# A change to a kernel

A Trainium2 kernel in raw Bass. Each change is traced through the code before it is run; then its result is given, and at the end why.

## The inputs

From the reference program:

~~~python
D_MODEL = 1024
BATCH = 1
SEQ = 512
DEPTH = 1
DEC_BATCH = 8
DEC_SEQ = 1
PAST_LEN = 4096
PAGE_SIZE = 128
PLE_DIM = 256
N_HEADS = 16
QK_NOPE = 64
QK_ROPE = 32
V_HEAD = 64
Q_LORA = 384
KV_LORA = 256
ROPE_THETA = 10000.0
ATTN_SCALE = (QK_NOPE + QK_ROPE) ** -0.5
Q_BLOCK = 128
C_CONV = 512
CONV_WIDTH = 31
CONV_STATE = CONV_WIDTH - 1
N_GROUPS = 4
EXPERTS_PER_GROUP = 8
N_EXPERTS = N_GROUPS * EXPERTS_PER_GROUP
TOP_K = 2
D_EXPERT = 256
MOE_BLOCK = 128
DN_ALPHA = (2 * DEPTH) ** 0.25
DN_BETA = (8 * DEPTH) ** -0.25
LN_EPS = 1e-5
RMS_EPS = 1e-6
NEG_INF = -1e30
OFF_KV = Q_LORA
OFF_KR = OFF_KV + KV_LORA
OFF_CONV = OFF_KR + QK_ROPE
OFF_GA = OFF_CONV + 2 * C_CONV
OFF_GB = OFF_GA + D_MODEL
D_IN = OFF_GB + D_MODEL
IN_OFFSETS = (OFF_KV, OFF_KR, OFF_CONV, OFF_GA, OFF_GB)
kernel_name = "hybrid_conv_mla_hiermoe_deepnorm_step"
~~~

The reference program's inputs, by name, type and shape:

~~~text
x_prompt: float32 [1, 512, 1024]
x_sample: float32 [8, 1, 1024]
cache_ckv: float32 [1, 320, 128, 256]
cache_krope: float32 [1, 320, 128, 32]
state_conv: float32 [1, 8, 30, 512]
page_table: int32 [8, 32]
p_prompt: float32 [1, 1, 512, 256]
p_sample: float32 [1, 8, 1, 256]
w_in: float32 [1, 1024, 3744]
q_norm_g: float32 [1, 384]
w_uq: float32 [1, 384, 1536]
kv_norm_g: float32 [1, 256]
w_uk: float32 [1, 256, 16, 64]
w_uv: float32 [1, 256, 16, 64]
w_o_attn: float32 [1, 1024, 1024]
w_dw: float32 [1, 31, 512]
b_dw: float32 [1, 512]
conv_ln_g: float32 [1, 512]
conv_ln_b: float32 [1, 512]
w_pw2: float32 [1, 512, 1024]
w_out: float32 [1, 1024, 1024]
ln1_g: float32 [1, 1024]
ln1_b: float32 [1, 1024]
w_group: float32 [1, 1024, 4]
w_router: float32 [1, 1024, 32]
w_gate: float32 [1, 32, 1024, 256]
w_up: float32 [1, 32, 1024, 256]
w_down: float32 [1, 32, 256, 1024]
ln2_g: float32 [1, 1024]
ln2_b: float32 [1, 1024]
w_ple_gate: float32 [1, 1024, 1024]
w_ple_proj: float32 [1, 256, 1024]
ple_norm_g: float32 [1, 1024]
~~~

## The kernel

This version passes the check below. Parts that the changes do not touch are left out, as marked.

~~~python
from contextlib import ExitStack
import numpy as np
import concourse.bass as bass
from concourse import mybir
F32 = mybir.dt.float32
I32 = mybir.dt.int32
U32 = mybir.dt.uint32
ALU = mybir.AluOpType
ACT = mybir.ActivationFunctionType
AX = mybir.AxisListType
P = 128
D = 1024
NPR = 512
NS = 8
T = NPR + NS
TH = T // 2
KD = D // P
QL, KVL, ROPE, NOPE, VH = 384, 256, 32, 64, 64
# ... lines 19 to 28 left out
PAGE, NPAGES = 128, 32
# ... lines 30 to 33 left out
NEXP, NGRP, EPG, DE = 32, 4, 8, 256
CAP = 64
EPAIRS = NEXP // 2
LOAD_ORDER = [0, 1, 2, 5, 6, 3, 7, 8, 9, 4, 10, 11, 12, 13, 14, 15]
SECOND = {3: EPAIRS, 4: EPAIRS + 1}
PASS = [(b, k) for k, w in enumerate(LOAD_ORDER) for b in (w, SECOND.get(w)) if b is not None]
NPASS = len(PASS)
LAST_USE = {k: i for i, (b, k) in enumerate(PASS)}
OVB = 2 * T // CAP
FIXED, TWICE = 6, 4
# ... lines 44 to 46 left out
EW1 = KD * 2 * DE
EW = EW1 + 2 * D
TILES = 5
ROWS = [P, P, P, P, NS]
ORDER = [4, 3, 2, 1, 0]
ORDER2 = [0, 4, 1, 2, 3]
# ... lines 53 to 61 left out
    kind, j = UNITS[i]
# ... lines 63 to 71 left out
    kind, h = UNITS[q // 2][0], q % 2
# ... lines 73 to 88 left out
N_INI = 8
N_NRM = 4 + 5 + 3
# ... lines 91 to 97 stand in the diff
SCALE = float((NOPE + ROPE) ** -0.5)
ALPHA = float(2.0 ** 0.25)
LN_EPS, RMS_EPS = 1e-5, 1e-6
BIG = 3.0e38
# ... lines 102 to 108 left out
assert CTHR - CXG == KD * P
CGID = CTHR + 8
CEID = CGID + 32
CTWO = CEID + CAP
# ... lines 113 to 119 stand in the diff
VL2G = VDW + KC * CW
VL2B = VL2G + KD
# ... lines 122 to 124 left out
A_MIX = 0
# ... lines 126 to 166 left out
A_WBIG = A_EXT
A_LN = A_WBIG + 8192
A_RT = A_LN + 2048
A_X1 = A_RT + 2048
A_RW = A_X1 + TILES * D
A_X1T = A_RW + 288
A_W0 = A_X1T + 1024
# ... lines 174 to 179 stand in the diff
A_HTS = A_HS + 512
assert A_HTS + 256 <= A_OT
A_Y = A_W1 + 2 * EW
A_PLT = A_Y + 2048
A_GT = A_PLT + 2 * T
assert A_GT + P <= A_EXT
A_WPP = A_Y
A_PG = A_X1T
# ... lines 188 to 198 left out
PLG1, PLG2 = 3, 6
# ... lines 200 to 210 left out
def decoder_layer(nc, a, o):
    ctx = ExitStack()
    with ctx:
        def sb(name, shape, dt=F32):
            return ctx.enter_context(nc.sbuf_tensor(name, shape, dt))
        def sem(name):
            return ctx.enter_context(nc.semaphore(name))
        arena = sb("arena", [P, ARENA])
        ps = ctx.enter_context(nc.psum_tensor("ps", [P, 8, 512], F32))
        def at(off, n):
            return arena[:, off:off + n]
        con = sb("con", [P, NCON])
        vec = sb("vec", [P, NVEC])
        pages = sb("pages", [1, NS * NPAGES], I32)
# ... lines 225 to 238 left out
        mixT = at(A_MIX, KD * T).rearrange("p (k t) -> p k t", k=KD)
# ... lines 240 to 284 left out
        wbig = at(A_WBIG, KD * D).rearrange("p (k n) -> p k n", k=KD)
        wpp = at(A_WPP, 2 * D).rearrange("p (k n) -> p k n", k=2)
        x1 = at(A_X1, TILES * D).rearrange("p (t n) -> p t n", t=TILES)
        lnr = at(A_LN, 2 * D).rearrange("p (t n) -> p t n", t=2)
# ... lines 289 to 292 left out
        bst = sb("bst", [P, 2, 6])
# ... lines 294 to 306 left out
        ms, ms2, pos, ef, gx, gg = (by_tile(n) for n in (32, 32, 32, 2, 4, 4))
# ... lines 308 to 314 stand in the diff
        slotr, slotb = (route(2 * TILES).rearrange("p (k t) -> p k t", k=2) for _ in range(2))
        slotx = route(4 * TILES, U32).rearrange("p (x k t) -> p x k t", x=2, k=2)
        idf, idm = (route(NPB + 2) for _ in range(2))
        assert rt[0] <= A_X1
        inrow = at(A_XGT, 2 * TILES * CAP).rearrange("p (k t r) -> p k t r", k=2, t=TILES)
        inblk = at(A_XGT + 2 * TILES * CAP, 2 * TILES * SLOTS // CAP).rearrange("p (k t b) -> p k t b", k=2, t=TILES)
        assert A_XGT + 2 * TILES * (CAP + SLOTS // CAP) <= A_OT
        gates = sb("gates", [P, 2, TILES])
# ... lines 323 to 334 stand in the diff
        sgE = at(A_HS, 256)
# ... lines 336 to 339 left out
        pgr = at(A_PG, D)
# ... lines 341 to 353 left out
        pz = at(A_PZ, D)
# ... lines 355 to 360 stand in the diff
        s_w1 = [sem("s_w1" + x) for x in "abcd"]
        s_wq = sem("s_wq")
# ... lines 363 to 398 left out
        s_pw = [sem("s_pwa"), sem("s_pwb")]
        s_rw = [sem("s_rwa"), sem("s_rwb")]
# ... lines 401 to 422 left out
        s_wo = [sem("s_woa"), sem("s_wob")]
        s_b = sem("s_b")
        s_bt = sem("s_bt")
        s_mt = sem("s_mt")
# ... lines 427 to 432 stand in the diff
        s_fe = sem("s_fe")
        s_fl = sem("s_fl")
        s_x1 = [sem(f"s_x1{t}") for t in range(TILES)]
        s_r = sem("s_r")
# ... lines 437 to 441 left out
        s_wx = [sem(f"s_w{q}") for q in range(3)]
        s_wd = [sem(f"s_d{q}") for q in range(3)]
        s_plw = sem("s_plw")
        s_plg = [sem("s_plga"), sem("s_plgb")]
        s_pp = sem("s_pp")
        s_ppe = sem("s_ppe")
# ... lines 448 to 469 left out
        s_fr = sem("s_fr")
# ... lines 471 to 476 stand in the diff
                self.xt = sem(n + "xt")
# ... lines 478 to 490 left out
        OV_SLOT, OV_LOADS = 0, sum(k % 3 == 0 for k in range(EPAIRS))
# ... lines 492 to 507 left out
        def _(sp):
            for q in range(4):
                sp.dma_start(xT[:, X_AT[q]:X_AT[q + 1]], a["xT"][:, X_AT[q]:X_AT[q + 1]]).then_inc(s_x[q], 16)
            sp.wait_ge(s_x[1], 16)
# ... lines 512 to 516 left out
            sp.dma_start(pages[:], a["pages"]).then_inc(s_con, 16)
            sp.dma_start(exs[:], a["state"]).then_inc(s_con, 16)
            sp.dma_start(wuq[:], a["wuq"]).then_inc(s_wq, 16)
            sp.dma_start(ukt[:], a["ukt"]).then_inc(s_wq, 16)
# ... lines 521 to 542 left out
            for s in range(2):
                sp.dma_start(pw[:, s], a["wpair"][s]).then_inc(s_pw[s], 16)
                sp.dma_start(wr[:, s], a["wrope"][s]).then_inc(s_rw[s], 16)
            for p in range(2, PAIRS):
                sp.wait_ge(s_gv, p - 1)
                sp.dma_start(pw[:, p % 2], a["wpair"][p]).then_inc(s_pw[p % 2], 16)
                if p in (2, 4):
                    sp.wait_ge(s_gr, p // 2)
                    sp.dma_start(wr[:, p // 2 - 1], a["wrope"][p // 2 + 1]).then_inc(s_rw[p // 2 - 1], 16)
            sp.dma_start(wo[0], a["wo"][0]).then_inc(s_wo[0], 16)
            sp.wait_ge(s_gv, PAIRS)
            sp.wait_ge(s_pw[0], 16 * PAIRS // 2)
            sp.wait_ge(s_pw[1], 16 * PAIRS // 2)
            sp.dma_start(wo[1], a["wo"][1]).then_inc(s_wo[1], 16)
# ... lines 557 to 559 left out
            sp.dma_start(wbig[:, 0:2], a["w_out"][:, 0:2]).then_inc(s_wb, 16)
            sp.wait_ge(s_o, PAIRS)
            sp.dma_start(rw[:], a["w_rt"]).then_inc(s_wb, 16)
            with sp.Fori(1, KD // 2) as i:
                for s in range(2):
                    sp.wait_ge(s_b, 2 * i + s - 1)
                    sp.dma_start(wo[s], a["wo"][bass.ds(2 * i + s, 1)].rearrange("a p k m -> (a p) k m")
                                 ).then_inc(s_wo[s], 16)
                sp.dma_start(wbig[:, bass.ds(2 * i, 2)], a["w_out"][:, bass.ds(2 * i, 2)]).then_inc(s_wb, 16)
            sp.dma_start(x1[:, 0:4], a["x"][0:NPR].rearrange("(t p) n -> p t n", p=P)).then_inc(s_wb, 16)
            sp.dma_start(x1[0:NS, 4], a["x"][NPR:T]).then_inc(s_wb, 16)
            sp.dma_start(lnr[:], a["lnrows"][:, 0:2]).then_inc(s_wb, 16)
            def expert_weights(s, x, e, down):
                lo, hi, done = (EW1, EW, s_wd) if down else (0, EW1, s_wx)
# ... lines 574 to 576 left out
            for down in range(2):
                for x in range(2):
                    expert_weights(0, x, x, down)
            sp.wait_ge(s_mt, KD)
            sp.dma_start(wpp[:], a["w_plp"]).then_inc(s_plw, 16)
            sp.dma_start(plT[:], a["plT"]).then_inc(s_plw, 16)
            for down in range(2):
                for x in range(2):
# ... lines 585 to 591 stand in the diff
                store_x1(u)
            sp.wait_ge(s_f, TILES)
            for down in range(2):
# ... lines 595 to 604 stand in the diff
                if k <= 4:
                    for q in range(4):
                        lo, hi = EW1 // 4 * q, EW1 // 4 * (q + 1)
# ... lines 608 to 611 left out
                        for x in range(2):
                            sp.dma_start(wx[k % 3][:, x, lo:hi], a["wexp"][bass.ds(e[x], 1), :, lo:hi].rearrange("a p n -> (a p) n")
                                         ).then_inc((s_half, s_qw)[k - 3] if q else s_wx[k % 3], 16)
                elif k < EPAIRS - 1:
                    for x in range(2):
                        expert_weights(k % 3, x, e[x], 0)
# ... lines 618 to 635 stand in the diff
                sp.dma_start(gd[k * T:k * T + NPR].rearrange("(t p) o -> t (p o)", p=P), gT[g0:g0 + TILES - 1]).then_inc(s_zf, 16)
                sp.dma_start(gd[k * T + NPR:(k + 1) * T].rearrange("(t p) o -> t (p o)", t=1), gT[g0 + TILES - 1:g0 + TILES, 0:NS]
                             ).then_inc(s_zf, 16)
            for k in range(3, EPAIRS):
                early = k + 1 < EPAIRS and LAST_USE[k - 2] == LAST_USE[k - 3] + 1
# ... lines 641 to 645 left out
            def load_x(u):
                t = ORDER2[u]
                sp.dma_start(fx[0:ROWS[t], t], x1d[t * P:t * P + ROWS[t]]).then_inc(s_yl[u], 16)
            def load_results(u):
                t = ORDER2[u]
                n = ROWS[t]
                for k in range(2):
                    sp.dma_start(yl[t][0:n, k], ybd[k * T + t * P:k * T + t * P + n]).then_inc(s_yl[u], 16)
            def load_gate(k):
                sp.dma_start(plg[k], a["w_plg"][:, k]).then_inc(s_half if k >= PLG2 else s_plg[k >= PLG1], 16)
            sp.wait_ge(m.y, LAST_USE[EPAIRS - 3] + 1)
# ... lines 657 to 664 left out
            for k in range(2):
                sp.dma_start(ln2r[:, k], a["lnrows"][:, 2 + k]).then_inc(s_plw, 16)
            sp.wait_ge(m.y, LAST_USE[EPAIRS - 2] + 1)
# ... lines 668 to 671 left out
            sp.wait_ge(s_r, R_STEPS)
            blocks = sp.value_load(ovi[0:1, 16:17], min_val=0, max_val=OVB)
            def weights(p, s, i):
                sp.wait_ge(m.y, p)
                sp.sem_inc(s_own, 1)
                for x in range(2):
                    e = sp.value_load(ovi[0:1, bass.ds(2 * (p - NPASS) + x, 1)], min_val=0, max_val=NEXP - 1)
                    for down in range(2):
                        expert_weights(OV_SLOT, x, e, down)
            overflow(sp, blocks, weights)
            sp.wait_ge(s_ovd, 1)
            for x in range(2):
                sp.wait_ge(s_yw[x], 16 * NPASS // 2)
            load_results(1)
# ... lines 686 to 694 stand in the diff
                    sp.wait_ge(s_fy, u + h + 1)
                    sp.dma_start(o["y"][t * P:t * P + ROWS[t], part], yo[0:ROWS[t], u % 2, part]).then_inc(s_yo[u % 2], 16)
# ... lines 697 to 700 left out
        def _(pe):
# ... lines 702 to 708 left out
            def unit(i, half):
# ... lines 710 to 751 left out
                else:
                    for k in range(KD // 2 * half, KD // 2 * (half + 1)):
                        if i == 0 and k in X_AT:
                            pe.wait_ge(s_x[X_AT.index(k)], 16)
                        if i == 0 and k == 2:
                            pe.wait_ge(s_half, 16)
# ... lines 758 to 782 left out
            def query_latent():
# ... lines 784 to 786 left out
                for i in range(4):
                    for j in range(4):
                        half, e = j // 2, 4 * (j % 2) + i
# ... lines 790 to 897 left out
            def scores(p, s, x):
                hh = 2 * p + x
# ... lines 900 to 915 left out
            def turn(p, s, x):
                hh = 2 * p + x
# ... lines 918 to 1038 left out
            def b_block(j, s, n):
                pe.wait_ge(s_wo[s], 16 * n)
# ... lines 1041 to 1053 left out
            def turn_x1(u):
                n = ROWS[ORDER[u]]
                if u < TILES - 1:
                    pe.wait_ge(s_fd, FD * (u + 1))
                if u >= 1:
# ... lines 1059 to 1065 stand in the diff
                        y.then_inc(s_fx, 1)
            def logits_x1(u):
                n = ROWS[ORDER[u]]
                if u < TILES - 1:
                    pe.wait_ge(s_fe, 3 * u + 2)
                if u >= 2:
                    pe.wait_ge(s_r, LOGITS_READ[u])
# ... lines 1073 to 1080 left out
            def turn_logits(u):
# ... lines 1082 to 1091 left out
            narrow(0, lambda k: mixT[:, k, NPR:T], lambda k: wbig[:, k], mixed).then_inc(s_f, 1)
            for u in range(1, TILES):
                t, b = ORDER[u], 2 * (u % 2)
                if u == 2:
# ... lines 1096 to 1109 stand in the diff
                n = ROWS[t]
                if 0 not in halves:
                    pass
                elif u == 0:
                    pe.wait_ge(s_plw, 32)
                    pe.wait_ge(s_fd, FD * 3 + 1)
                elif u == 1:
                    pe.wait_ge(s_fd, FD * 4 + 1)
                else:
                    pe.wait_ge(s_ppe, u - 1)
# ... lines 1120 to 1126 left out
            pe.wait_ge(s_r, R_EARLY)
# ... lines 1128 to 1136 left out
            pe.wait_ge(s_r, R_RANK)
# ... lines 1138 to 1153 left out
            def rows_in(p, xs, gathered):
                pe.wait_ge(s_xg[xs], gathered)
                if not (isinstance(p, int) and p == 0):
                    pe.wait_ge(m.xa, p)
                    pe.wait_ge(m.xd, p)
# ... lines 1159 to 1165 stand in the diff
                for k in range(KD):
                    if isinstance(p, int) and p == LAST_USE[3] and k == KD // 4:
                        pe.wait_ge(s_half, 16 + 96)
# ... lines 1169 to 1178 stand in the diff
            def turn_h(p):
                pe.wait_ge(m.hs, p + 1)
# ... lines 1181 to 1183 left out
            def down(p, slot, loaded):
                pe.wait_ge(m.he, p + 1)
                if not (isinstance(p, int) and p == 0):
                    pe.wait_ge(m.ya, p)
                    pe.wait_ge(m.yd, p)
                pe.wait_ge(s_wd[slot], loaded)
                for c in range(2):
                    for h in range(2):
# ... lines 1192 to 1198 stand in the diff
            rows_in(0, 0, 16)
            pe.wait_ge(s_ppe, TILES)
            for p, (b, k) in enumerate(PASS):
                if p == 2:
# ... lines 1203 to 1209 stand in the diff
                    pe.wait_ge(s_r, R_STEPS)
# ... lines 1211 to 1217 stand in the diff
                    turn_h(p)
            def direct(i):
# ... lines 1220 to 1224 left out
                        y.then_inc(s_dp, 1)
            pe.wait_ge(s_hot, 4 * DIRECT)
# ... lines 1227 to 1238 stand in the diff
                down(p, OV_SLOT, loaded)
                pe.wait_ge(m.ya, p + 1)
                pe.wait_ge(m.yd, p + 1)
                pe.wait_ge(s_hot, N_HOT + 5 * (p - NPASS) + 4)
# ... lines 1243 to 1245 left out
                pe.wait_ge(s_hot, N_HOT + 5 * (p - NPASS) + 5)
# ... lines 1247 to 1262 left out
            for u, t in enumerate(ORDER2):
# ... lines 1264 to 1271 left out
                elif u < TILES - 1:
                    for k in range(KD):
                        if u == 0:
                            pe.wait_ge(s_hc, k + 1)
# ... lines 1276 to 1282 stand in the diff
                            turn_x2(u + 1)
# ... lines 1284 to 1296 left out
        def _(act):
# ... lines 1298 to 1310 left out
            act.dma_start(w1[:, 0, 2:KD], a["w1"][0, :, 2:KD]).then_inc(s_half, 16)
            act.wait_ge(s_x[0], 16)
            block_in(1)
            act.wait_ge(s_x[2], 16)
# ... lines 1315 to 1390 left out
            def soft(p, x):
                hh = 2 * p + x
                for n, i in enumerate((0, 2, 1, 3)):
                    act.wait_ge(s_mx, 4 * hh + n + 1)
                    nc.scalar.mul(nb[:, x, i:i + 1], mx[:, x, i:i + 1], -SCALE).then_inc(s_nb, 1)
                    act.wait_ge(s_nb, 4 * hh + n + 1)
                    q = prob[:, x, POFF[i]:POFF[i] + (i + 1) * P]
                    av(q, q, ACT.Exp, bias=nb[:, x, i:i + 1], scale=SCALE, accum_out=rs[:, x, i:i + 1]).then_inc(s_ex, 1)
            def out_p(p, x):
                hh = 2 * p + x
                if p > 0:
                    act.wait_ge(s_o, p)
                for n, (bank, i) in enumerate(((7, 1), (6, 3))):
                    act.wait_ge(s_tp, 3 * hh + n + 2)
# ... lines 1405 to 1450 left out
            def logits_out(u):
                n = ROWS[ORDER[u]]
                act.wait_ge(s_fl, 2 * u + 1)
                av(lT[0:36, 0:n], ps[0:36, 6 + u % 2, 0:n], ACT.Copy).then_inc(s_fe, 1)
            act.wait_ge(s_f, 1)
            for j in range(4):
# ... lines 1457 to 1463 stand in the diff
                    logits_out(w)
            def ple_out(u):
                t, b = ORDER[u], 2 - 2 * (u % 2)
                n = ROWS[t]
# ... lines 1468 to 1470 left out
                if u == 0:
                    for h in range(2):
                        y = av(x1[0:n, t, 512 * h:512 * (h + 1)], ps[32 * h:32 * h + n, b, :], ACT.Copy)
# ... lines 1474 to 1488 stand in the diff
            def gate(p):
                act.wait_ge(m.h, p + 1)
                av(sgE, ps[:, 2, 0:DE], ACT.Silu).then_inc(m.sg, 1)
            def rows_out(p, s, stored):
                act.wait_ge(m.y, p + 1)
                if stored is not None:
# ... lines 1495 to 1500 stand in the diff
                gate(p)
                if p == 0:
                    act.wait_ge(s_r, R_STEPS)
# ... lines 1504 to 1506 left out
                if p + 2 < NPASS:
# ... lines 1508 to 1581 left out
        def _(dve):
# ... lines 1583 to 1766 left out
            def masks(p, x):
                hh = 2 * p + x
# ... lines 1769 to 1777 left out
            def scale(p, x):
                hh = 2 * p + x
# ... lines 1780 to 1785 left out
            def out_p(p, x):
                hh = 2 * p + x
# ... lines 1788 to 1794 left out
            def own():
                last = negm[:].rearrange("p (r g) -> p r g", r=2)[:, :, 7]
# ... lines 1797 to 1866 left out
            def norm(n, x, stats_sem, base, root_sem, root_n, g, b):
                for hh in range(2):
                    v.bn_stats(bst[0:n, hh], x[:, hh * 512:(hh + 1) * 512]).then_inc(stats_sem, 1)
                dve.wait_ge(stats_sem, base + 2)
                v.bn_aggr(mv[0:n], bst[0:n].rearrange("p h s -> p (h s)")).then_inc(stats_sem, 1)
                dve.wait_ge(stats_sem, base + 3)
                v.scalar_tensor_tensor(out=x, in0=x, scalar=mv[0:n, 0:1], in1=g[0:n], op0=ALU.subtract,
                                       op1=ALU.mult).then_inc(stats_sem, 1)
                dve.wait_ge(root_sem, root_n)
                v.reciprocal(rstd[0:n, 1:2], rstd[0:n, 0:1]).then_inc(stats_sem, 1)
                dve.wait_ge(stats_sem, base + 5)
                v.scalar_tensor_tensor(out=x, in0=x, scalar=rstd[0:n, 1:2], in1=b[0:n], op0=ALU.mult,
                                       op1=ALU.add).then_inc(stats_sem, 1)
            def logits(u):
# ... lines 1881 to 1883 left out
                v.tensor_copy(L[0:n, t, 0:4], ps[0:n, 6 + u % 2, P:P + 4]).then_inc(s_r, 1)
                v.tensor_copy(L[0:n, t, 8:40], ps[0:n, 6 + u % 2, P + 4:P + 36]).then_inc(s_r, 1)
            v.memset(L, 0.0).then_inc(s_ini, 1)
            dve.wait_ge(s_ini, N_INI + 1)
            v.memset(L[:, :, 4:8], -BIG).then_inc(s_ini, 1)
# ... lines 1889 to 1896 left out
            def step(ins):
                ins.then_inc(s_r, 1)
                count[0] += 1
                dve.wait_ge(s_r, count[0])
            def logits_in(u):
                logits(u)
                count[0] += 2
                dve.wait_ge(s_r, count[0])
            def choices(lo, hi):
# ... lines 1906 to 1933 left out
                if lo == 0:
                    dve.wait_ge(s_rp, 1)
                step(v.tensor_tensor(ohs[:, r], oh[:, 0, r], oh[:, 1, r], ALU.add))
            assert ORDER == list(range(TILES))[::-1]
            for u, t in enumerate(ORDER):
# ... lines 1939 to 1944 stand in the diff
                v.scalar_tensor_tensor(out=x, in0=x, scalar=ALPHA,
# ... lines 1946 to 1953 stand in the diff
                if u == 2:
                    choices(3, 5)
                    logits_in(2)
                if u == 3:
                    assert count[0] == LOGITS_READ[4], count
                    choices(2, 3)
                    logits_in(3)
# ... lines 1961 to 1973 stand in the diff
            dve.wait_ge(s_fx, TILES + 1)
            dve.wait_ge(s_fl, 2 * (TILES - 1) - 1)
            for k in range(4, KD):
# ... lines 1977 to 1983 stand in the diff
            assert count[0] == R_RANK, count
            eid = con[:, CEID:CEID + NEXP]
# ... lines 1986 to 1988 left out
            v.tensor_tensor(two, cnt, con[:, CTWO:CTWO + NEXP], ALU.is_gt)
# ... lines 1990 to 2025 left out
            dve.wait_ge(s_f, TILES)
            io = con[:, CROW:CROW + CAP].unsqueeze(1).to_broadcast([P, 2 * TILES, CAP])
            v.tensor_tensor(inrow.rearrange("p k t r -> p (k t) r"), io,
                            slotr.rearrange("p k t -> p (k t)").unsqueeze(2).to_broadcast([P, 2 * TILES, CAP]),
                            ALU.is_equal).then_inc(s_rt2, 1)
            for k in range(2):
                for t in range(TILES):
                    v.tensor_scalar(inblk[:, k, t], con[:, CEID:CEID + SLOTS // CAP], slotb[:, k, t:t + 1],
                                    con[:, CTOK + TILES * k + t:CTOK + TILES * k + t + 1], ALU.is_equal,
                                    ALU.mult).then_inc(s_rb, 1)
            dve.wait_ge(s_rp, 3)
# ... lines 2037 to 2047 stand in the diff
                v.tensor_copy(xgT[s][:, 4:8], ps[:, 1, :].rearrange("p (k n) -> p k n", k=4)).then_inc(m.xd, 1)
# ... lines 2049 to 2052 left out
            step(v.tensor_tensor(ovc, oend[0:1].unsqueeze(1).to_broadcast([1, 16, 32]),
# ... lines 2054 to 2079 left out
            def one_hot(out, i, col, done):
# ... lines 2081 to 2083 left out
                v.tensor_scalar(tok2[:, i], con[:, CEID:CEID + 2], -float(CAP), tok[:, i:i + 1], ALU.mult, ALU.add).then_inc(s_hot, 1)
                dve.wait_ge(s_hot, done + 2)
                v.tensor_tensor(o3, con[:, CEID:CEID + CAP].unsqueeze(1).to_broadcast([P, 2, CAP]),
                                tok2[:, i].unsqueeze(2).to_broadcast([P, 2, CAP]), ALU.is_equal).then_inc(s_hot, 1)
# ... lines 2088 to 2098 left out
            for p in range(NPASS):
                hidden(p)
                if p == 0:
# ... lines 2102 to 2104 left out
                    v.tensor_copy(gT[0:2 * TILES], ps[0:2 * TILES, 5, 0:P]).then_inc(s_r, 1)
# ... lines 2106 to 2117 left out
            def extra(p, s, i):
# ... lines 2119 to 2122 left out
                dve.wait_ge(m.ic, 3 * (p - NPASS + 1))
                dve.wait_ge(s_gs, 16 * (DIRECT + p - NPASS + 1))
                one_hot(ohot, DIRECT, idc[:, 4:5], N_HOT + 5 * (p - NPASS))
                dve.wait_ge(s_yl[0], 48)
                dve.wait_ge(s_dp, 2 + p - NPASS + 1)
                v.tensor_tensor(fx[:, 0], fx[:, 0], ps[:, 6:8, :].rearrange("p h n -> p (h n)"), ALU.add).then_inc(s_hot, 1)
                dve.wait_ge(s_hot, N_HOT + 5 * (p - NPASS) + 5)
# ... lines 2130 to 2137 left out
            def front(u):
# ... lines 2139 to 2141 left out
                if u == 0:
                    for hh in range(2):
                        v.bn_stats(bst[:, hh], x[:, hh * 512:(hh + 1) * 512]).then_inc(s_hf, 1)
                    dve.wait_ge(s_hf, 6)
                    v.bn_aggr(mv[:], bst[:].rearrange("p h s -> p (h s)")).then_inc(s_hf, 1)
# ... lines 2147 to 2154 left out
                norm(n, x, s_hf, b + 2, s_hr, u + 1, ln2r[:, 0], ln2r[:, 1])
            def gated(u):
                t = ORDER2[u]
# ... lines 2158 to 2167 stand in the diff
                n = ROWS[t]
# ... lines 2169 to 2175 left out
                    dve.wait_ge(s_yo[u % 2], 16 * (u // 2))
                v.scalar_tensor_tensor(out=yo[0:n, u % 2], in0=pz[0:n], scalar=rms[0:n, 2:3], in1=fx[0:n, t],
# ... lines 2178 to 2184 stand in the diff
            v.tensor_tensor(fx[:, 0], fx[:, 0], ln2r[:, 1], ALU.add).then_inc(s_aff, 1)
# ... lines 2186 to 2188 left out
            last(0)
            front(3)
            gated(1)
            last(1)
            front(4)
            gated(2)
# ... lines 2195 to 2200 stand in the diff
                dve.wait_ge(s_hg, TILES + h)
                v.tensor_tensor(q, q, x1[:, ORDER2[-1], part], ALU.mult).then_inc(s_pm, 1)
                dve.wait_ge(s_pm, TILES + h)
                if h == 2:
                    v.tensor_tensor_reduce(sqf[:, part], q, q, 1.0, 0.0, ALU.mult, ALU.add, rms[:, 5:6]).then_inc(s_hs, 1)
                    dve.wait_ge(s_hs, 2 * TILES + 1)
                    v.tensor_reduce(rms[:, 0:1], rms[:, 3:6], AX.X, ALU.add).then_inc(s_hb, 1)
                dve.wait_ge(s_fy, TILES - 1)
                v.tensor_tensor(pz[:, part], q, pgr[:, part], ALU.mult).then_inc(s_pzd, 1)
# ... lines 2210 to 2219 left out
        def _(pool):
# ... lines 2221 to 2240 left out
            pool.wait_ge(s_f, TILES)
# ... lines 2242 to 2246 left out
            pool.wait_ge(s_r, R_IDX)
# ... lines 2248 to 2276 left out
            def extra(p, s, i):
                pool.wait_ge(m.xt, p + 1)
                gp.tensor_copy(idc[:, s:s + 1], idx[:, bass.ds(p + 2, 1)]).then_inc(m.ic, 1)
                gp.tensor_copy(idc[:, 2 + s:3 + s], idy[:, bass.ds(p, 1)]).then_inc(m.ic, 1)
                gp.tensor_copy(idc[:, 4:5], idx[:, bass.ds(p, 1)]).then_inc(m.ic, 1)
                pool.wait_ge(m.ic, 3 * (p - NPASS + 1))
# ... lines 2283 to 2292 left out
                pool.wait_ge(s_yw[s], 16 * (i + NPASS // 2 + 1))
                pool.sem_inc(s_own, 1)
                pool.wait_ge(s_hot, N_HOT + 5 * (p - NPASS) + 5)
# ... lines 2296 to 2298 left out
def constants():
    con = np.zeros((P, NCON), np.float32)
    q = np.arange(P)
    con[:, CI:CI + P] = np.eye(P)
    con[:, C1:C1 + P] = 1.0
    con[:, CU:CU + P] = q[:, None] < q[None, :]
    con[:, CM + 384:CM + 512] = np.where(q[None, :] <= q[:, None], 0.0, NEG)
# ... lines 2306 to 2312 stand in the diff
        con[:, CTOK + t] = t * P + q - FREE
# ... lines 2314 to 2319 stand in the diff
        for r in range(ROPE):
            con[64 + r, CSEL + 32 * j + r] = con[96 + r, CSEL + 32 * j + r] = 1.0
    half = ROPE // 2
    inv = (1.0 / (10000.0 ** (np.arange(half, dtype=np.float32) / half))).astype(np.float32)
    pos = np.concatenate([np.arange(NPR), np.full(NS, PAGE * NPAGES)]).astype(np.float32)
    ang = (pos[None, :] * inv[:, None]).astype(np.float32)
# ... lines 2326 to 2369 left out
    con, rope = constants()
# ... lines 2371 to 2407 left out
~~~

## The check

Each version is built for the chip and then run in the instruction-level simulator with its race detector on. The run must end, and the outputs must be finite and agree with the reference within bounds. A version can fail by a data race, a semaphore race, a deadlock, NaN or inf, wrong values, a read of memory that it has not written, or a refusal by the build. The simulator fills memory that was never written with NaN and refuses most reads of bytes that still belong to an earlier tile. The race detector takes semaphore waits and drains, with what follows from them, as order. Queue order serves between TensorE's matmuls and transposes, except in the row-tile case below; on another engine it does not order a compute instruction's write after an earlier compute instruction's read, whatever the distance. It also counts as data races, when nothing orders them, two engines on one PSUM bank and 32-partition quadrant, reads included; two matmuls from different row tiles of one tiling mode into one bank and quadrant; and two Pool instructions in which different Q7 cores both read or both write the same 16 partitions, the cores being counted from each operand's start partition. A wait on an engine's compute instruction covers its earlier compute instructions. Most reads of SBUF or PSUM bytes last written under another tensor's name are refused, padding included.

## Change 1, to the kernel above

~~~diff
--- before.py
+++ after.py
@@ -91,7 +91,7 @@
 CONV_STEPS = KC * CW
 LN_STEPS, FD = 10, 7
 R_EARLY = 39
-R_EXP, R_EXP2, R_RANK, R_IDX, R_IDS, R_STEPS = 43, 48, 51, 74, 78, 92
+R_EXP, R_EXP2, R_RANK, R_IDX, R_IDS, R_STEPS = 43, 48, 51, 74, 77, 91
 LOGITS_READ = {2: 2, 3: 4, 4: 17}
 HF_STEPS = 8
 TURNED = [KD + 2 * u for u in range(TILES)]
@@ -113,7 +113,8 @@
 CTOK = CTWO + 32
 CVAL = CTOK + 2 * TILES
 CBLK = CVAL + 1
-CRQ = CBLK + 16
+CPART = CBLK + 16
+CRQ = CPART + 1
 CROW = CRQ + 1
 NCON = CROW + CAP
 VQG, VKG, VBD, VLG, VLB, VDW = 0, 3, 5, 9, 13, 17
@@ -174,6 +175,9 @@
 A_W1 = A_OT
 A_W2 = A_WBIG
 assert A_W2 + 2 * EW == A_X1
+A_WLAST = A_X1
+A_LATE = A_WLAST + EW
+assert A_WLAST + EW1 == A_X1 + (TILES - 1) * D and A_LATE + 256 + NEXP == A_W0
 A_XG = A_MIX
 A_XGT = A_XG + 2048
 A_HS = A_XGT + 1024
@@ -308,7 +312,7 @@
         ohs6 = route((TILES + 1) * 32).rearrange("p (t e) -> p t e", e=32)
         ohs = ohs6[:, 0:TILES]
         oh = route(2 * TILES * 32).rearrange("p (k t e) -> p k t e", k=2, t=TILES)
-        cmp8 = at(A_X1T, 256).rearrange("p (e m) -> p e m", m=8)
+        cmp8 = at(A_LATE, 256).rearrange("p (e m) -> p e m", m=8)
         cnt, nov, oend, one32 = (route(32) for _ in range(4))
         two, upto, before, place, far, near, shift = (route(32) for _ in range(7))
         slotf = route(2 * TILES).rearrange("p (k t) -> p k t", k=2)
@@ -323,12 +327,13 @@
         slotu = sb("slotu", [P, 2, TILES], U32)
         ovf = sb("ovf", [1, 17])
         ovi = sb("ovi", [1, 17], I32)
-        ovc = at(A_X1T, 512).rearrange("p (b e) -> p b e", b=16)[0:1]
-        plc = at(A_X1T, 1024).rearrange("p (b e) -> p b e", b=32)[0:1]
-        ids = pages[0:1, 0:NEXP]
+        ovc = at(A_PLT, 512).rearrange("p (b e) -> p b e", b=16)[0:1]
+        plc = at(A_LATE + 256, NEXP)[0:NEXP]
+        ids = sb("ids", [NEXP, 1], I32)
         idx = sb("idx", [P, NPB + 2], U32)
         idy = sb("idy", [P, NPB + 2], U32)
         idc = sb("idc", [P, 5], U32)
+        wlast = at(A_WLAST, EW)
         wx = [at(off, 2 * EW).rearrange("p (x n) -> p x n", x=2) for off in (A_W0, A_W1, A_W2)]
         xg = at(A_XG, 2 * D).rearrange("p (s n) -> p s n", s=2)
         xgT = [r.rearrange("p (k n) -> p k n", k=KD) for r in (at(A_XGT, KD * P), con[:, CXG:CXG + KD * P])]
@@ -355,6 +360,7 @@
         parts = at(A_X1T, D)
         x1d = nc.dram_tensor("x1_scratch", (2 * T, D), F32, kind="Internal").ap()
         ybd = nc.dram_tensor("y_scratch", (2 * T, D), F32, kind="Internal").ap()
+        pld = nc.dram_tensor("embedding_scratch", (T, D), F32, kind="Internal").ap()
         gd = nc.dram_tensor("gate_scratch", (2 * T, 1), F32, kind="Internal").ap()
         s_con = sem("s_con")
         s_x = [sem("s_x" + x) for x in "abcd"]
@@ -427,6 +433,7 @@
         s_wb = sem("s_wb")
         s_fc = sem("s_fc")
         s_f = sem("s_f")
+        s_f0 = sem("s_f0")
         s_fd = sem("s_fd")
         s_fa = sem("s_fa")
         s_fx = sem("s_fx")
@@ -471,6 +478,9 @@
         s_qw = sem("s_qw")
         s_half = sem("s_half")
         s_aff = sem("s_aff")
+        s_wl, WL0 = s_wo[0], 16 * KD // 2
+        s_ps, PS0 = s_wo[1], 16 * KD // 2
+        s_pl = [(s_pw[0], 64), (s_pw[1], 64), (s_rw[0], 32), (s_rw[1], 32), (s_wq, 32)]
         class Moe:
             def __init__(self, n):
                 self.ic = sem(n + "ic")
@@ -585,7 +595,7 @@
                     expert_weights(1, x, 2 + x, down)
             def store_x1(u):
                 t = ORDER[u]
-                sp.wait_ge(s_fd, FD * (u + 1) + (2 if u == TILES - 1 else 0))
+                sp.wait_ge(s_fd, FD * (u + 1) + (3 if u == TILES - 1 else 0))
                 for k in range(2):
                     sp.dma_start(x1d[k * T + t * P:k * T + t * P + ROWS[t]], x1[0:ROWS[t], t]).then_inc(s_x1[u], 16)
             for u in range(TILES - 1):
@@ -595,10 +605,21 @@
                 expert_weights(2, 0, 4, down)
             store_x1(TILES - 1)
             expert_weights(2, 1, 5, 0)
+            def last_expert(lo, hi):
+                sp.dma_start(wlast[:, lo:hi], a["wexp"][NEXP - 1, :, lo:hi]).then_inc(s_wl, 16)
+            sp.wait_ge(s_r, R_RANK)
+            sp.wait_ge(s_ps, PS0 + 16)
+            last_expert(EW1, EW)
+            for u in range(1, TILES - 1):
+                sp.wait_ge(s_ps, PS0 + 16 * (u + 1))
+                last_expert(ORDER[u] * D, (ORDER[u] + 1) * D)
             sp.wait_ge(s_r, R_IDS)
+            sp.wait_ge(s_ps, PS0 + 16 * TILES)
+            last_expert(0, D)
             def gate_up_weights(k):
                 n = numbers[2 * (k % 3):2 * (k % 3) + 2]
-                sp.load(n, ids[0:1, 2 * LOAD_ORDER[k]:2 * LOAD_ORDER[k] + 2])
+                for x in range(2):
+                    sp.load(n[x:x + 1], ids[2 * LOAD_ORDER[k] + x:2 * LOAD_ORDER[k] + x + 1, 0:1])
                 if k > 4:
                     sp.wait_ge(m.h, LAST_USE[k - 3] + 1)
                 e = [sp.snap(n[x], min_val=0, max_val=NEXP - 1) for x in range(2)]
@@ -618,18 +639,16 @@
                 else:
                     for half in range(2):
                         lo, hi = EW1 // 2 * half, EW1 // 2 * (half + 1)
-                        for x in range(2):
-                            sp.dma_start(wx[k % 3][:, x, lo:hi], a["wexp"][bass.ds(e[x], 1), :, lo:hi].rearrange("a p n -> (a p) n")
-                                         ).then_inc(s_half if half else s_wx[k % 3], 16)
+                        sp.dma_start(wx[k % 3][:, 0, lo:hi], a["wexp"][bass.ds(e[0], 1), :, lo:hi].rearrange("a p n -> (a p) n")
+                                     ).then_inc(s_half if half else s_wx[k % 3], 16)
             def down_weights(k):
                 n = numbers[2 * (k % 3):2 * (k % 3) + 2]
                 sp.wait_ge(m.y, LAST_USE[k - 3] + 1)
-                for x in range(2):
+                for x in range(2 if k < EPAIRS - 1 else 1):
                     expert_weights(k % 3, x, sp.snap(n[x], min_val=0, max_val=NEXP - 1), 1)
             gate_up_weights(3)
             sp.wait_ge(s_r, R_STEPS)
             expert_weights(2, 1, 5, 1)
-            sp.dma_start(pgr[:], a["lnrows"][:, 4]).then_inc(s_plw, 16)
             sp.wait_ge(s_r, R_STEPS + 1)
             for k in range(2):
                 g0 = k * TILES
@@ -686,9 +705,20 @@
             load_results(2)
             for k in range(PLG2, KD):
                 load_gate(k)
-            for u in range(3, TILES):
-                load_x(u)
-                load_results(u)
+            def load_embedding(u):
+                t = ORDER2[u]
+                sp.dma_start(x1[0:ROWS[t], t], pld[t * P:t * P + ROWS[t]]).then_inc(s_pl[u][0], 16)
+            sp.wait_ge(s_plw, 64)
+            load_embedding(0)
+            sp.dma_start(pgr[:], a["lnrows"][:, 4]).then_inc(s_plw, 16)
+            load_embedding(1)
+            load_x(3)
+            load_results(3)
+            load_embedding(2)
+            load_x(4)
+            load_results(4)
+            load_embedding(3)
+            load_embedding(4)
             for u, t in enumerate(ORDER2):
                 for h in range(1 + (u == TILES - 1)):
                     part = slice(512 * h, 512 * (h + 1)) if u == TILES - 1 else slice(0, D)
@@ -1059,7 +1089,7 @@
                     pe.wait_ge(s_fe, 3 * u - 1)
                 for k in range(KD):
                     if u == TILES - 1 and k % 4 == 0:
-                        pe.wait_ge(s_fd, FD * u + 6 + k // 4)
+                        pe.wait_ge(s_fd, FD * u + 7 + k // 4)
                     y = tr(ps[:, 4 + k // 4, (k % 4) * P:(k % 4) * P + n], x1[0:n, ORDER[u], k * P:(k + 1) * P],
                            ident[0:n, 0:n])
                     if k == KD - 1 or (u == TILES - 1 and k == 3):
@@ -1096,14 +1126,17 @@
                     pe.wait_ge(s_fc, 4)
                 if u >= 3:
                     pe.wait_ge(s_fd, FD * (u - 2) + 1)
-                for k in range(KD):
-                    if u == 2 and k in (1, 2, 3):
-                        (turn_x1, logits_x1, turn_logits)[k - 1](0)
-                    if u >= 2 and k in (4, 5, 6):
-                        (turn_x1, logits_x1, turn_logits)[k - 4](u - 1)
-                    for h in range(2):
-                        y = mm(ps[:, b + h, :], mixT[:, k, t * P:(t + 1) * P], wbig[:, k, h * 512:(h + 1) * 512],
-                               start=(k == 0), stop=(k == KD - 1))
+                last = u == TILES - 1
+                for n in range(2 * KD):
+                    h, k = divmod(n, KD) if last else (n % 2, n // 2)
+                    if u == 2 and n in (2, 4, 6):
+                        (turn_x1, logits_x1, turn_logits)[n // 2 - 1](0)
+                    if u >= 2 and n in (8, 10, 12):
+                        (turn_x1, logits_x1, turn_logits)[n // 2 - 4](u - 1)
+                    y = mm(ps[:, b + h, :], mixT[:, k, t * P:(t + 1) * P], wbig[:, k, h * 512:(h + 1) * 512],
+                           start=(k == 0), stop=(k == KD - 1))
+                    if last and n == KD - 1:
+                        y.then_inc(s_f0, 1)
                 y.then_inc(s_f, 1)
             def ple_rows(u, halves=(0, 1)):
                 t, b = ORDER[u], 2 - 2 * (u % 2)
@@ -1159,7 +1192,13 @@
                 for k in range(KD):
                     y = tr(ps[:, k // 4, (k % 4) * P:(k % 4 + 1) * P], xg[:, xs, k * P:(k + 1) * P], ident)
                 y.then_inc(m.xt, 1)
+            def expert_of(p, slot, x):
+                return wlast if isinstance(p, int) and p == NPASS - 1 and x == 1 else wx[slot][:, x]
+            def loaded_of(k):
+                return 32 * (k // 3 + 1) - (16 if k == EPAIRS - 1 else 0)
             def gate_up(p, slot, loaded, turned):
+                if isinstance(p, int) and p == NPASS - 1:
+                    pe.wait_ge(s_wl, WL0 + 16 * TILES)
                 pe.wait_ge(m.xa, p + 1)
                 pe.wait_ge(m.xd, p + 1)
                 pe.wait_ge(s_wx[slot], loaded)
@@ -1169,10 +1208,10 @@
                     if isinstance(p, int) and p == LAST_USE[4] and k == KD // 4:
                         pe.wait_ge(s_qw, 96)
                     if isinstance(p, int) and p == NPASS - 1 and k == KD // 2:
-                        pe.wait_ge(s_half, 16 + 96 + 32)
+                        pe.wait_ge(s_half, 16 + 96 + 16)
                     for x in range(2):
                         y = mm(ps[64 * x:64 * x + 64, 2, :], turned[:, k, 64 * x:64 * x + 64],
-                               wx[slot][:, x, k * 512:(k + 1) * 512], start=(k == 0), stop=(k == KD - 1))
+                               expert_of(p, slot, x)[:, k * 512:(k + 1) * 512], start=(k == 0), stop=(k == KD - 1))
                     if isinstance(p, int) and p < 2 and k % 2 == 1 and k < KD - 1:
                         y.then_inc(s_fr, 1)
                 y.then_inc(m.h, 1)
@@ -1192,7 +1231,7 @@
                         for x in range(2):
                             o0 = EW1 + c * D + h * 512
                             y = mm(ps[64 * x:64 * x + 64, 6 + h, :], htT[:, c, 64 * x:64 * x + 64],
-                                   wx[slot][:, x, o0:o0 + 512], start=(c == 0), stop=(c == 1))
+                                   expert_of(p, slot, x)[:, o0:o0 + 512], start=(c == 0), stop=(c == 1))
                 y.then_inc(m.y, 1)
             pe.wait_ge(s_r, R_IDX)
             pe.wait_ge(s_ppe, TILES - 1)
@@ -1203,7 +1242,7 @@
                     pe.wait_ge(s_r, R_STEPS)
                     blocks = pe.value_load(ovi[0:1, 16:17], min_val=0, max_val=OVB)
                 slot, n = weight_slot(k)
-                gate_up(p, slot, 32 * n, xgT[p % 2])
+                gate_up(p, slot, loaded_of(k), xgT[p % 2])
                 if p == 0:
                     rows_in(1, 1, 16)
                     turn_h(0)
@@ -1211,7 +1250,7 @@
                     tr(ps[0:2 * TILES, 5, 0:P], gates[:].rearrange("p k t -> p (k t)"), ident).then_inc(s_rp, 1)
                 else:
                     slot, n = weight_slot(PASS[p - 1][1])
-                    down(p - 1, slot, 32 * n)
+                    down(p - 1, slot, loaded_of(PASS[p - 1][1]))
                 if p + 2 < NPASS:
                     rows_in(p + 2, p % 2, 16 * (p // 2 + 2))
                 if p > 0:
@@ -1227,12 +1266,12 @@
             for i in range(DIRECT - 1):
                 direct(i)
             slot, n = weight_slot(EPAIRS - 1)
-            down(NPASS - 1, slot, 32 * n)
+            down(NPASS - 1, slot, loaded_of(EPAIRS - 1))
             direct(DIRECT - 1)
             for _ in range(5):
                 mm(ps[:, 2, 0:256], ident, con[:, CI:CI + 256], start=True, stop=True)
             def extra(p, s, i):
-                loaded = 32 * (2 * i + s + OV_LOADS + 1)
+                loaded = 32 * (2 * i + s + OV_LOADS + 1) - 16
                 rows_in(p, s, 16 * (i + NPASS // 2 + 1))
                 gate_up(p, OV_SLOT, loaded, xgT[0])
                 turn_h(p)
@@ -1276,7 +1315,7 @@
                         if k == PLG1 and u == 0:
                             pe.wait_ge(s_plg[1], 16 * (PLG2 - PLG1))
                         if k == PLG2 and u == 0:
-                            pe.wait_ge(s_half, 16 + 96 + 32 + 16 * (KD - PLG2))
+                            pe.wait_ge(s_half, 16 + 96 + 16 + 16 * (KD - PLG2))
                         if k == KD - 1 and u == 0:
                             turn_x2(1)
                         if k == KD - 2 and u >= 2:
@@ -1457,7 +1496,7 @@
                 av(parts[0:NS, j * D // 4:(j + 1) * D // 4], ps[32 * j:32 * j + NS, 0, 0:D // 4], ACT.Copy).then_inc(s_fc, 1)
             for u, t in enumerate(ORDER):
                 n = ROWS[t]
-                act.wait_ge(s_fd, FD * u + 4)
+                act.wait_ge(s_fd, FD * u + (5 if u == TILES - 1 else 4))
                 av(rstd[0:n, 0:1], mv[0:n, 1:2], ACT.Sqrt, bias=eps[0:n, 1:2]).then_inc(s_fa, 1)
                 for w in ((), (0, 1), (2,), (3,), ())[u]:
                     x1_out(w)
@@ -1474,15 +1513,22 @@
                 else:
                     y = av(x1[0:n, t], ps[0:n, b:b + 2, :].rearrange("p h n -> p (h n)"), ACT.Copy)
                 y.then_inc(s_ppe, 1)
+            def ple_store(u):
+                t = ORDER[u]
+                act.wait_ge(s_ppe, u + 1)
+                act.dma_start(pld[t * P:t * P + ROWS[t]], x1[0:ROWS[t], t]).then_inc(s_ps, 16)
             x1_out_last()
             logits_out(TILES - 1)
             ple_out(0)
+            ple_store(0)
             act.wait_ge(s_r, R_EXP)
             av(gg[:], gx[:], ACT.Exp).then_inc(s_ra, 1)
             act.wait_ge(s_r, R_EXP2)
             av(gf, gf, ACT.Exp).then_inc(s_ra, 1)
             for u in range(1, TILES):
                 ple_out(u)
+                if u < TILES - 1:
+                    ple_store(u)
             def rows_in(p, s):
                 act.wait_ge(m.xt, p + 1)
                 av(xgT[s][:, 0:4], ps[:, 0, :].rearrange("p (k n) -> p k n", k=4), ACT.Copy).then_inc(m.xa, 1)
@@ -1495,6 +1541,7 @@
                     act.wait_ge(s_yw[s], stored)
                 av(yb[:, s, 0:512], ps[:, 6, :], ACT.Copy).then_inc(m.ya, 1)
             rows_in(0, 0)
+            ple_store(TILES - 1)
             for p in range(NPASS):
                 if p == 2:
                     blocks = act.value_load(ovi[0:1, 16:17], min_val=0, max_val=OVB)
@@ -1939,6 +1986,18 @@
                 n = ROWS[t]
                 x = x1[0:n, t]
                 b = 2 * (u % 2)
+                if u == TILES - 1:
+                    for hh in range(2):
+                        if hh == 0:
+                            dve.wait_ge(s_f0, 1)
+                        else:
+                            dve.wait_ge(s_f, TILES)
+                        q = x[:, hh * 512:(hh + 1) * 512]
+                        v.scalar_tensor_tensor(out=q, in0=q, scalar=ALPHA, in1=ps[:, b + hh, :],
+                                               op0=ALU.mult, op1=ALU.add).then_inc(s_fd, 1)
+                        dve.wait_ge(s_fd, FD * u + 2 * hh + 1)
+                        v.bn_stats(bst[:, hh], q).then_inc(s_fd, 1)
+                    break
                 dve.wait_ge(s_f, u + 1)
                 if u == 0:
                     dve.wait_ge(s_fc, 4)
@@ -1946,8 +2005,7 @@
                                        in1=ps[0:n, b:b + 2, :].rearrange("p h n -> p (h n)") if u else parts[0:n],
                                        op0=ALU.mult, op1=ALU.add).then_inc(s_fd, 1)
                 dve.wait_ge(s_fd, FD * u + 1)
-                if u < TILES - 1:
-                    norm(n, x, s_fd, FD * u + 1, s_fa, u + 1, lnr[:, 0], lnr[:, 1])
+                norm(n, x, s_fd, FD * u + 1, s_fa, u + 1, lnr[:, 0], lnr[:, 1])
                 if u == 1:
                     logits_in(0)
                     logits_in(1)
@@ -1961,13 +2019,11 @@
                     choices(1, 2)
                     assert count[0] == R_EARLY, count
             f0 = FD * (TILES - 1)
-            for hh in range(2):
-                v.bn_stats(bst[:, hh], x[:, hh * 512:(hh + 1) * 512]).then_inc(s_fd, 1)
-            dve.wait_ge(s_fd, f0 + 3)
+            dve.wait_ge(s_fd, f0 + 4)
             v.bn_aggr(mv[:], bst[:].rearrange("p h s -> p (h s)")).then_inc(s_fd, 1)
             dve.wait_ge(s_fa, TILES)
             v.reciprocal(rstd[:, 1:2], rstd[:, 0:1]).then_inc(s_fd, 1)
-            dve.wait_ge(s_fd, f0 + 5)
+            dve.wait_ge(s_fd, f0 + 6)
             for hh in range(2):
                 q = x[:, hh * 512:(hh + 1) * 512]
                 v.tensor_scalar(q, q, mv[:, 0:1], rstd[:, 1:2], ALU.subtract, ALU.mult).then_inc(s_fd, 1)
@@ -1977,7 +2033,7 @@
                 v.tensor_scalar(x1T[:, k], ps[:, 5, (k - 4) * P:(k - 3) * P], vec[:, VL1G + k:VL1G + k + 1],
                                 vec[:, VL1B + k:VL1B + k + 1], ALU.mult, ALU.add).then_inc(s_aff, 1)
             v.tensor_tensor(x, x, lnr[:, 0], ALU.mult).then_inc(s_fd, 1)
-            dve.wait_ge(s_fd, f0 + 8)
+            dve.wait_ge(s_fd, f0 + 9)
             v.tensor_tensor(x, x, lnr[:, 1], ALU.add).then_inc(s_fd, 1)
             logits_in(TILES - 1)
             choices(0, 1)
@@ -2037,11 +2093,10 @@
             step(v.tensor_scalar(idf[:, 0:NPB], ps[:, 6, 0:NPB], float(FREE), None, ALU.add))
             step(v.tensor_copy(idy[:, 0:NPB], idf[:, 0:NPB]))
             assert count[0] == R_IDX, count
-            step(v.tensor_tensor(plc, place[0:1].unsqueeze(1).to_broadcast([1, NEXP, NEXP]),
-                                 con[0:1, CEID:CEID + NEXP].unsqueeze(2).to_broadcast([1, NEXP, NEXP]), ALU.is_equal))
-            step(v.tensor_tensor(plc, plc, con[0:1, CEID:CEID + NEXP].unsqueeze(1).to_broadcast([1, NEXP, NEXP]), ALU.mult))
-            step(v.tensor_reduce(shift[0:1], plc, AX.X, ALU.add))
-            step(v.tensor_copy(ids, shift[0:1]))
+            step(v.scalar_tensor_tensor(out=plc, in0=place[0:NEXP], scalar=con[0:NEXP, CPART:CPART + 1],
+                                        in1=con[0:NEXP, CEID:CEID + NEXP], op0=ALU.is_equal, op1=ALU.mult))
+            step(v.tensor_reduce(shift[0:NEXP, 0:1], plc, AX.X, ALU.add))
+            step(v.tensor_copy(ids[:], shift[0:NEXP, 0:1]))
             assert count[0] == R_IDS, count
             def rows_in(p, s):
                 dve.wait_ge(m.xt, p + 1)
@@ -2158,10 +2213,13 @@
                 n = ROWS[t]
                 q = sg[0:n, u % 2]
                 dve.wait_ge(s_hg, u + 1)
+                dve.wait_ge(s_pl[u][0], s_pl[u][1] + 16)
                 v.tensor_tensor(q, q, x1[0:n, t], ALU.mult).then_inc(s_pm, 1)
                 dve.wait_ge(s_pm, u + 1)
                 if u >= 1:
                     dve.wait_ge(s_fy, u)
+                else:
+                    dve.wait_ge(s_plw, 80)
                 v.tensor_tensor(pz[0:n], q, pgr[0:n], ALU.mult).then_inc(s_pzd, 1)
             def last(u):
                 t = ORDER2[u]
@@ -2178,7 +2236,7 @@
                                        op0=ALU.mult, op1=ALU.add).then_inc(s_fy, 1)
             dve.wait_ge(s_ppe, TILES)
             front(0)
-            dve.wait_ge(s_plw, 80)
+            dve.wait_ge(s_plw, 64)
             dve.wait_ge(s_ht, 2)
             v.tensor_tensor(fx[:, 0], fx[:, 0], ln2r[:, 0], ALU.mult).then_inc(s_aff, 1)
             dve.wait_ge(s_aff, 5)
@@ -2195,6 +2253,7 @@
             last(2)
             gated(3)
             last(3)
+            dve.wait_ge(s_pl[TILES - 1][0], s_pl[TILES - 1][1] + 16)
             for h in range(3):
                 part = slice(LAST_AT[h], LAST_AT[h + 1])
                 q = sg[:, 0, part]
@@ -2306,7 +2365,7 @@
     con[:, CTHR:CTHR + 8] = CAP * np.arange(1, 9)
     con[:, CGID:CGID + 32] = np.arange(32) // EPG
     con[:, CEID:CEID + CAP] = np.arange(CAP)
-    con[:, CTWO:CTWO + 32] = np.where(np.arange(32) < FIXED, BIG, CAP)
+    con[:, CTWO:CTWO + 32] = np.where((np.arange(32) < FIXED) | (np.arange(32) == NEXP - 1), BIG, CAP)
     for b in range(NS):
         con[b, CSV + 32 * b:CSV + 32 * (b + 1)] = 1.0
     for t in range(TILES):
@@ -2314,6 +2373,7 @@
         con[:, CTOK + TILES + t] = T + t * P + q - FREE
     r = np.arange(CAP)
     con[:, CROW + 8 * (r % 8) + (r // 8 + r % 8) % 8] = r
+    con[:, CPART] = q
     con[:, CVAL] = (TILES - 1) * P + q < T
     con[:, CBLK:CBLK + 16] = NEXP + TWICE - 1 + np.arange(16)
     for j in range(4):
~~~

### Trace

1. Hunks in order.
- `R_IDS` 78 to 77, `R_STEPS` 92 to 91.
- New constant column `CPART`; `CRQ`, `CROW` and `NCON` move by one.
- `A_WLAST`, `A_LATE` are laid over x1, rw and x1T; `cmp8` and `plc` move to `A_LATE`, `ovc` to `A_PLT`; `ids` becomes its own [32,1] tensor.
- New DRAM scratch `pld`; new `s_f0`; reused semaphores `s_wl`, `s_ps`, `s_pl`.
- `store_x1` waits +3. SP gains `last_expert` loads; `gate_up_weights` reads ids by partition; pair 15 loads only x=0.
- The `pgr` load moves late; `load_embedding` reloads x1 from `pld`.
- PE: the last mixed tile goes bank by bank; turn waits +7; `expert_of`, `loaded_of`.
- ACT: sqrt wait +5, `ple_store`.
- DVE: the last x1 tile is split by halves; `plc` shrinks to three steps; `gated` waits.
- Constants: `CTWO` is BIG for expert 31, and `CPART` = q.

2. Layout. EW1 = 8·512 = 4096 and EW = 6144. x1 is 5120 words, rw 288, x1T 1024, so A_W0 = A_X1 + 6432. A_LATE + 256 + 32 = A_X1 + 6432, so both asserts hold. `wlast` gate/up covers tiles 0 to 3; its down part covers tile 4, rw and 736 words of x1T. `cmp8` and `plc` lie in the last 288 words, outside `wlast`. One arena tensor holds all, so the name rule is met.

3. Step counts. Four DVE steps become three (compare-multiply, reduce, copy), which matches 77 and 91. `plc` reads `place[0:NEXP]` on 32 partitions. `two` is computed on full partitions from `cnt`; the lines that form `place` are left out. `con[:, CPART] = q` supplies the scalar. All operands are in quadrant 0. Closed as far as printed.

4. Does expert 31 always stand at place 31? `CTWO` is BIG at index 31, so `is_gt` never marks it. The computation of `place` is left out; no printed line moves an unmarked last expert. `LOAD_ORDER[15]` is pair 15, whose x=1 is place 31, and pass 17 is its only pass.

5. Load counts for pair 15, slot 0: five earlier loads give `s_wx[0]` 160, plus 16 makes 176. `loaded_of(15)` = 32·6 − 16 = 176. `s_wd[0]` is 176 too. The second half adds 16 to `s_half`, so 16+96+16 = 128 matches. The overflow count is 32·7 − 16 = 208 for the first extra pass: 176 + 32. Closed.

6. `s_fd` in the last tile, f0 = 28: STT 1, stats 2, STT 3, stats 4, aggregate 5, reciprocal 6, two scalings 7 and 8, multiply 9, add 10. ACT sqrt waits f0+5; DVE waits f0+6; `turn_x1` waits f0+7 and f0+8; the add waits f0+9; the store waits 35+3 = f0+10. All match.

7. Mixed matmuls. For u=4, n = 0..7 fill bank 0 and n = 7 raises `s_f0`; n = 8..15 fill bank 1. The inserted turns fall at n = 8, 10, 12 as before, at k = 4, 5, 6 for u = 2 and 3. DVE's first half waits `s_f0`, its second `s_f` = 5. No cycle appears.

8. Was another reader of f0+1 left behind? `ple_rows(1)` still has `pe.wait_ge(s_fd, FD * 4 + 1)`. Its base is b = 0. Formerly f0+1 meant that DVE had read both banks 0 and 1; now it covers bank 0 only, and bank 1 is read by f0+3. The body and the calls are left out. If both halves are issued before the f0+7 wait of `turn_x1(4)`, PE writes bank 1 against the DVE read. The `halves` argument may keep the second half later. This remains a possible bank race, undecided on the printed lines.

9. Reused semaphores. `s_wo[0]` and `s_wo[1]` each get one first load and three loop loads: 64, equal to `WL0` and `PS0`. `s_pw` has four loads each, 64. `s_rw` has two each, 32. `s_wq` shows two, 32. PE waits `WL0 + 16 * TILES`, the full total of five loads, so the order among them does not matter. Closed.

10. `s_ps` is different. ACT issues `ple_store(0)` with `.then_inc(s_ps, 16)`, waits `R_EXP` and `R_EXP2`, runs `ple_out(1)` and issues `ple_store(1)` on the same semaphore; stores 2, 3 and 4 follow. SP waits intermediate values: `PS0 + 16`, then `PS0 + 16 * (u + 1)` = 96, 112, 128, then 144.

11. Does anything hold store 1 until store 0 has completed, or until SP has seen 80? Before store 1, ACT waits on `s_r`, on inputs to `ple_out`, and on its own `s_ppe`. `s_r` values 43 and 48 come from DVE; SP's wait on `R_RANK` = 51 comes after those. ACT never waits on `s_ps`, and after its wait for `PS0 + 16` SP raises nothing that ACT needs between the stores. So stores 0 and 1 can be in flight together.

12. Then `s_ps >= 80` can be met by part of store 0's increments and part of store 1's. The Trainium skill's DMA page says exactly this: a DMA raises its semaphore from up to 16 independent engines, and two in flight on one semaphore let the wait pass before the earlier has landed. It asks for one semaphore per in-flight slot. It also says completion is not FIFO per issuing engine, so ACT's queue order does not rescue it. Store 0 covers only 8 rows while store 1 covers 128, so their engine shares differ.

13. Consequence: after the 80 wait SP writes `last_expert(EW1, EW)` over x1 tile 4, the source of store 0. The same holds at 96 for tile 3 with stores 2 and 3 behind. Other printed uses show separate slots: `s_x1` has one per tile, `s_pl` uses five different semaphores.

14. Remaining places. SP reaches `load_embedding` after `s_yw` totals for all 18 passes, so `wlast` reads are over, and after 144 on `s_ps`, which is the full total. `pgr` follows `s_plw` 64, so 80 is unambiguous, and `gated(0)` waits 80. `ovc` over plT needs the PLE matmuls finished; the deciding PE lines are left out. The Trainium skill does not say whether a register load may start at any partition.

15. Ranking. The intermediate waits on `s_ps` are a fault on every schedule by the check's own definition, since different increments can meet them. The bank 1 wait in step 8 is only possible. The forecast is a semaphore race, first at SP's wait for `PS0 + 16`.

Verdict before the run: it fails with a semaphore race (chance of passing: 23 in 100).

### Result

The version failed with a semaphore race.

~~~text
SemaphoreRace: Activation (I-6530) increments semaphore 175:s_wob from 80 to 96 and is not ordered after SP (I-1327)'s wait for it >= 80, which can be met by Activation (I-6520) (incremented it to 80) and also by this update: on hardware the wait may pass after either.
~~~

## Trying a fix

Steps 10 to 12 found this. `s_wob` is `s_ps`: I-6520 is `ple_store(0)` reaching 80, I-6530 `ple_store(1)` reaching 96, I-1327 SP's wait for `PS0 + 16`. Each store must follow its predecessor's completion; an ACT wait supplies that without new semaphores. `s_wl` is awaited only in full.

~~~diff
--- before.py
+++ after.py
@@ -1517,4 +1517,5 @@
                 t = ORDER[u]
                 act.wait_ge(s_ppe, u + 1)
+                act.wait_ge(s_ps, PS0 + 16 * u)
                 act.dma_start(pld[t * P:t * P + ROWS[t]], x1[0:ROWS[t], t]).then_inc(s_ps, 16)
             x1_out_last()
~~~

Store u now issues only at 64 + 16u, after every earlier increment has landed, so SP's 80, 96, 112, 128 and 144 each have one meaning. The new waits depend only on loads and stores already issued, so no cycle appears and no count moves. What remains is a fault that the first one may have hidden: the bank 1 wait of step 8, or a left-out reader of memory that `wlast` or `ovc` now occupies. Chance of passing: 72 in 100.

The patched version passed the check.

The pass confirms that ordering each store after its predecessor's completion cures the race; no chip ran it. "Each store must follow its predecessor's completion" is too strong: a separate semaphore per store, or a store issued after SP's wait, would also serve. The patch keeps the change whole but gives up having two stores in flight, and ACT's later work waits too. The wait at u = 0, for 64, was not tested alone.

## Why change 1 failed

The rule that decides the case is the check's own: an increment that could meet a wait in place of one that it counts is safe only when ordered after that wait or after the increments that it counted. Before the change, `s_wo[1]` carried only the `wo` loads; in the loop SP waits on `s_b` before issuing each. `store_x1` had `s_x1[u]`, one semaphore per tile, and there was no `pld` store to read x1.

A chip could be harmed too. After a false 80, `last_expert(EW1, EW)` can overwrite x1 tile 4, the source of store 0, before the store has read it, and the same holds for tiles 3, 2 and 1 after a false 96, 112 or 128; tile 0 waits for the full 144. How often that would happen is not run.

The trace in hindsight. The forecast was right, and by the true cause. Steps 10 to 12 decided it, and the wait named in step 15 is the one in the message. Step 8's doubt about bank 1 rests on left-out lines; the patched version keeps those printed lines unchanged and passes, so no race was flagged there. Steps 3 and 4 rested on the left-out computation of `place`, and step 14 left the `ovc` overlay and the register load open; the patched version keeps these as well, which settles them for the check only.

To carry over. When several DMAs raise one semaphore and an engine waits for intermediate totals, check that each DMA that such a wait does not count is ordered after that wait or after the increments that it counts. Otherwise give the DMAs separate semaphores, or wait only for the full total.
